# A change to a kernel

A Trainium2 kernel in Tile. Each change is traced through the code before it is run; then its result is given, and at the end why.

## The inputs

From the reference program:

~~~python
D_MODEL = 1024
BATCH = 1
SEQ = 4096
DEPTH = 1
CTX_LEN = 256
GRID_W = 64
D_HGRN = 512
HGRN_HEADS = 4
HGRN_HEAD_DIM = D_HGRN // HGRN_HEADS
HGRN_CHUNK = 64
D_CONV = 512
CONV_WIDTH = 31
D_MIX = D_HGRN + D_CONV
SPLITS = [D_HGRN, 2 * D_HGRN, 3 * D_HGRN, 4 * D_HGRN, 5 * D_HGRN,
          5 * D_HGRN + D_CONV, 5 * D_HGRN + 2 * D_CONV]
D_IN = 5 * D_HGRN + 3 * D_CONV
EPS = 1e-6
kernel_name = "hymba_hgrn2_conformer_dit_block"
_first_inputs = setup_inputs
_narrow_inputs = setup_inputs
_drawn_inputs = setup_inputs
def setup_inputs(seed: int = 0) -> dict:
    key = jax.random.key(seed)
    ks = jax.random.split(key, 20)
    nrm = jax.random.normal
    f32 = jnp.float32
    return {
        "x": nrm(ks[0], (BATCH, SEQ, D_MODEL), f32),
        "c": nrm(ks[1], (BATCH, D_MODEL), f32),
        "ctx": nrm(ks[2], (BATCH, CTX_LEN, D_MODEL), f32),
        "c_ctx": nrm(ks[3], (D_MODEL,), f32),
        "norm_g": 1.0 + 0.02 * nrm(ks[4], (DEPTH, D_MODEL), f32),
        "w_mod": 0.5 * D_MODEL ** -0.5 * nrm(ks[5], (DEPTH, D_MODEL, 3 * D_MODEL), f32),
        "b_mod": 0.02 * nrm(ks[6], (DEPTH, 3 * D_MODEL), f32),
        "w_in": D_MODEL ** -0.5 * nrm(ks[7], (DEPTH, D_MODEL, D_IN), f32),
        "lb_logits": 0.5 * nrm(ks[8], (DEPTH + 1, 2, D_HGRN), f32),
        "hgrn_norm_g": 1.0 + 0.02 * nrm(ks[9], (DEPTH, D_HGRN), f32),
        "conv_w": CONV_WIDTH ** -0.5 * nrm(ks[10], (DEPTH, CONV_WIDTH, D_CONV), f32),
        "conv_b": 0.02 * nrm(ks[11], (DEPTH, D_CONV), f32),
        "conv_ln_g": 1.0 + 0.02 * nrm(ks[12], (DEPTH, D_CONV), f32),
        "conv_ln_b": 0.02 * nrm(ks[13], (DEPTH, D_CONV), f32),
        "w_out": D_MIX ** -0.5 * nrm(ks[14], (DEPTH, D_MIX, D_MODEL), f32),
        "final_norm_g": 1.0 + 0.02 * nrm(ks[15], (D_MODEL,), f32),
    }
def setup_inputs(seed=0):
    import zlib
    import numpy as np
    out = dict(_first_inputs(seed))
    spreads = {}
    factors = {'ctx': 8.0,
     'c_ctx': 8.0,
     'norm_g': 8.0,
     'b_mod': 3.95,
     'hgrn_norm_g': 28.505,
     'conv_b': 24.531,
     'conv_ln_g': 40.192,
     'conv_ln_b': 39.072,
     'final_norm_g': 8.283}
    for name, (base, spread) in spreads.items():
        noise = np.random.default_rng([zlib.crc32(name.encode()), seed]).standard_normal(out[name].shape)
        drawn = base * np.exp(spread * noise) if base else spread * noise
        out[name] = __import__('jax').numpy.asarray(drawn.astype(out[name].dtype))
    for name, factor in factors.items():
        out[name] = (out[name] * factor).astype(out[name].dtype)
    return out
def setup_inputs(seed=0):
    out = dict(_narrow_inputs(seed))
    wider = {'hgrn_norm_g': 4.59, 'conv_ln_g': 4.67, 'conv_ln_b': 4.64, 'final_norm_g': 3.25}
    for name, times in wider.items():
        mean = out[name].mean()
        out[name] = (mean + times * (out[name] - mean)).astype(out[name].dtype)
    return out
def setup_inputs(seed=0):
    import zlib
    import numpy as np
    out = dict(_drawn_inputs(seed))
    spreads = {}
    factors = {}
    for name, (base, spread) in spreads.items():
        noise = np.random.default_rng([zlib.crc32(name.encode()), seed]).standard_normal(out[name].shape)
        drawn = base * np.exp(spread * noise) if base else spread * noise
        out[name] = __import__('jax').numpy.asarray(drawn.astype(out[name].dtype))
    for name, factor in factors.items():
        out[name] = (out[name] * factor).astype(out[name].dtype)
    return out
~~~

## The kernel

This version passes the check below. Parts that the changes do not touch are left out, as marked.

~~~python
from contextlib import ExitStack
import concourse.bass as bass
from concourse import mybir
from concourse._compat import with_exitstack
from concourse.masks import make_identity
F16 = mybir.dt.float16
BF16 = mybir.dt.bfloat16
F32 = mybir.dt.float32
F32R = mybir.dt.float32r
I32 = mybir.dt.int32
U8 = mybir.dt.uint8
AF = mybir.ActivationFunctionType
ALU = mybir.AluOpType
AX = mybir.AxisListType
PSUM = bass.MemoryType.PSUM
DRAM = bass.MemoryType.DRAM
P = 128
D = 1024
KC = D // P
T = 4096
TB = 256
NB = T // TB
CTX = 256
NH = 4
GW = 64
TAPS = 31
HALF = TAPS // 2
H = P // 2
EPS = 1e-6
LEVELS = (1, 2, 4, 8, 16, 32)
PASSES = ((0, 0), (1, 0), (0, 1))
G_Q, G_ZF, G_ZB, G_V, G_GA, G_U, G_UG, G_GB = range(8)
R_C, R_CC = 0, 8
R_NG, R_BM, R_LB, R_HG, R_CB, R_LG, R_LBI = 0, 8, 32, 48, 52, 56, 60
NROW = 64
def merge(*gens):
    runs = []
    for n, g in gens:
        runs.append([0, n, g])
    while runs:
        r = min(runs, key=lambda r: r[0] / r[1])
        try:
            next(r[2])
            r[0] += 1
        except StopIteration:
            runs.remove(r)
def chain(*gs):
    for g in gs:
        yield from g
def part(g, n):
    for _ in range(n):
        next(g)
        yield
def idle(n):
    for _ in range(n):
        yield
def rsqrt(nc, pool, out, v, n, tag, eng=None):
    eng = eng or nc.gpsimd
    y, t, h = out, pool.tile([P, n], F32, tag=tag + "t", name=tag + "t"), v
    nc.vector.tensor_scalar(y.bitcast(I32), v.bitcast(I32), -0.5, float(0x5F3759DF), ALU.mult, ALU.add)
    if n == 1:
        h = pool.tile([P, n], F32, tag=tag + "h", name=tag + "h")
        eng.tensor_scalar(h, v, -0.5, 0.0, ALU.mult, ALU.add)
    for _ in range(3):
# ... lines 65 to 67 left out
        else:
# ... lines 69 to 71 left out
            eng.tensor_tensor(y, y, t, ALU.mult)
def fap(t, off, dims):
    return bass.AP(t.tensor, t.offset + off, [list(t.ap[0])] + [list(d) for d in dims])
@with_exitstack
# ... lines 76 to 78 left out
):
# ... lines 80 to 82 left out
    cp = ctx.enter_context(tc.tile_pool(name="cp", bufs=1))
    sm = ctx.enter_context(tc.tile_pool(name="sm", bufs=2))
    dr = ctx.enter_context(tc.tile_pool(name="dr", bufs=1, space=DRAM))
    ps_pr = ctx.enter_context(tc.tile_pool(name="ps_pr", bufs=2, space=PSUM))
    ps_tr = ctx.enter_context(tc.tile_pool(name="ps_tr", bufs=2, space=PSUM))
    ps_lv = ctx.enter_context(tc.tile_pool(name="ps_lv", bufs=2, space=PSUM))
    ps_o = ctx.enter_context(tc.tile_pool(name="ps_o", bufs=2, space=PSUM))
    def const(shape, dt=F32, name=None):
        return cp.tile(shape, dt, tag=name, name=name)
    ident = const([P, P], name="ident")
# ... lines 93 to 97 left out
    s_b = const([P, NH, P], name="s_b")
    fb_all = const([P, T // P, NH], name="fb_all")
    lbv = const([P, 2, NH], name="lbv")
    oml = const([P, 2, NH], name="oml")
    gv = const([P, 2, KC], name="gv")
    shv = const([P, 2, KC], name="shv")
    ra = const([P, 2], name="ra")
    es = const([P, 2, 8], name="es")
    aTd = [dr.tile([P, 2, KC, TB], F16, tag=f"aTd{b}", name=f"aTd{b}") for b in range(NB)]
    opd = [dr.tile([P, NH * P], F32, tag=f"opd{g}", name=f"opd{g}") for g in range(T // P)]
    qbd = [dr.tile([P, NH * P], F32, tag=f"qbd{g}", name=f"qbd{g}") for g in range(T // P)]
    ubd = [dr.tile([P, NH * P], F32, tag=f"ubd{g}", name=f"ubd{g}") for g in range(T // P)]
    yrd = [dr.tile([P, 2, TB], F32, tag=f"yrd{b}", name=f"yrd{b}") for b in range(NB)]
    gud = [dr.tile([P, 2, TB], F32, tag=f"gud{b}", name=f"gud{b}") for b in range(NB)]
    gtd = dr.tile([P, D], F32, tag="gtd", name="gtd")
    gsd = dr.tile([2, D], F32, tag="gsd", name="gsd")
    w2d = {g: [dr.tile([P, 2, 2 * 512], F16, tag=f"w2d{g}_{i}", name=f"w2d{g}_{i}") for i in range(4)] for g in (G_GA, G_GB)}
    wod = [[dr.tile([P, KC, 512], F32, tag=f"wod{i}_{n}", name=f"wod{i}_{n}") for n in range(2)] for i in range(2)]
    def exponent(out_s, out_r, ssq):
        e = sm.tile([P, 2], F32, tag="expo", name="expo")[:, 0 : ssq.shape[1]]
        nc.vector.tensor_scalar(e, ssq, 2.0 ** -80, None, ALU.max)
        ei = e.bitcast(I32)
        nc.vector.tensor_scalar(ei, ei, 24, 23, ALU.logical_shift_right, ALU.logical_shift_left)
        nc.vector.tensor_scalar(out_r, e, 2.0 ** 64, None, ALU.mult)
        nc.vector.reciprocal(out_s, out_r)
        nc.vector.tensor_scalar(out_s, out_s, 2.0 ** 14, None, ALU.mult)
    sc2 = const([P, KC, 2], name="sc2")
    rwall = const([P, 8, 2], name="rwall")
    def group_scale(ssq, g):
        with tc.high_priority():
            tot = sm.tile([P, 1], F32, tag="tot", name="tot")
            nc.vector.tensor_reduce(tot, ssq, AX.X, ALU.add)
            pb = ps_lv.tile([P, 512], F32, tag="lv", name="pb")
            nc.tensor.matmul(pb[:, 0:1], ones, tot, start=True, stop=True)
            rw = rwall[:, g, :]
            tot2 = sm.tile([P, 1], F32, tag="tot2", name="tot2")
            nc.vector.tensor_copy(tot2, pb[:, 0:1])
            exponent(rw[:, 0:1], rw[:, 1:2], tot2)
    def evac_scale(g):
        for i in range(2):
            nc.vector.tensor_scalar(es[:, i, g : g + 1], rwall[:, g, 1:2], ra[:, i : i + 1], 2.0 ** -28, ALU.mult, ALU.mult)
    def split_chunk(hi, lo, st, g, dve=False):
        rw = rwall[:, g, 0:1]
        if dve:
            nc.vector.tensor_scalar(hi, st, rw, None, ALU.mult)
        else:
            nc.scalar.activation(hi, st, AF.Copy, scale=rw)
        nc.vector.scalar_tensor_tensor(lo, st, rw, hi, ALU.mult, ALU.subtract)
    def win_rows(g, k, n):
        return w_in[k * P : (k + n) * P, 512 * g : 512 * g + 512].rearrange("(k p) n -> p k n", p=P)
    wp = ctx.enter_context(tc.tile_pool(name="wp", bufs=1))
    e1 = ctx.enter_context(tc.tile_pool(name="e1", bufs=1))
    with ExitStack() as s1:
        W = {g: wp.tile([P, 2, KC, 512], F16, tag=f"w{g}", name=f"w{g}") for g in (G_ZF, G_V, G_U, G_UG)}
        pair = wp.tile([P, 2, 2, KC, 512], F16, tag="pair", name="pair")
        W[G_ZB], W[G_Q] = pair[:, 0], pair[:, 1]
        m1 = s1.enter_context(tc.tile_pool(name="m1", bufs=1))
        marks = {"sig": []}
        def after(ins):
            return tc.issue_after(ins.ins)
        def prep(src, r0, which, aT, spread=False):
            xt, ssq = [], sm.tile([P, 2], F32, tag="xssq", name="xssq")
            for i in range(2):
                t = e1.tile([P, D], F32, tag="xt", name="xt", bufs=2)
                nc.sync.dma_start(t, src[r0 + i * P : r0 + (i + 1) * P, :])
                xt.append(t)
            for i in range(2):
                junk = e1.tile([P, D], BF16, tag="A", name="junk")
                nc.scalar.activation(junk, xt[i], AF.Square, accum_out=ssq[:, i : i + 1])
            yield
            r = sm.tile([P, 2], F32, tag="xr", name="xr")
# ... lines 169 to 173 left out
            for hf in range(2):
                if spread and hf:
                    A = e1.tile([P, 4, TB], F32, tag="f", name="A2", bufs=2)
                else:
                    A = e1.tile([P, 4, TB], F32, tag="A", name="A")
                for k2 in range(2):
                    if spread and hf:
                        ps = ps_o.tile([P, 2, TB], F32, tag="o", name="ps_x")
                    else:
                        ps = ps_tr.tile([P, 2, TB], F32, tag="tr", name="ps_x")
# ... lines 184 to 194 left out
                marks["aT"] = nc.vector.tensor_tensor(aT[:, 1, sl, :], A, aT[:, 0, sl, :], ALU.subtract)
                yield
        N_PREP = 8
        def prep_rows(r0, aT):
            for i in range(2):
                t = e1.tile([P, D], F32, tag="xt", name="xt", bufs=2)
                hl = e1.tile([P, 2, D], F16, tag="A", name="hl")
                nc.sync.dma_start(t, x[r0 + i * P : r0 + (i + 1) * P, :])
                yield
                ssq = sm.tile([P, 1], F32, tag="xssq", name="xssq")
                nc.scalar.activation(hl[:, 0, :].bitcast(BF16), t, AF.Square, accum_out=ssq)
                nc.vector.tensor_scalar(ssq, ssq, 1.0 / D, EPS, ALU.mult, ALU.add)
                r = sm.tile([P, 1], F32, tag="xr", name="xr")
# ... lines 208 to 220 left out
        N_ROWS = 16
        def new_aT():
            return e1.tile([P, 2, KC, TB], F16, tag="aT", name="aT", bufs=2)
        def proj_cm(ps, w, aT, ct):
            for j in range(2):
                n = 0
                for wi, ai in PASSES:
                    for k in range(KC):
                        nc.tensor.matmul(ps[:, j, :], w[:, wi, k, (ct + j) * P : (ct + j + 1) * P], aT[:, ai, k, :],
                                         start=n == 0, stop=n == 23)
                        n += 1
                if j == 0:
                    yield
        def proj_v(which, aT, vt, i):
            pv = ps_pr.tile([P, 512], F32, tag="pr", name="pv")
            n = 0
            for wi, ai in PASSES:
                for k in range(KC):
                    nc.tensor.matmul(pv, aT[:, ai, k, i * P : (i + 1) * P], W[G_V][:, wi, k, :], start=n == 0, stop=n == 23)
                    n += 1
                    if n == 12:
                        yield
            nc.scalar.activation(vt, pv, AF.Copy, scale=es[:, which, G_V : G_V + 1])
            yield
        def proj_f(which, aT, fts):
            for d, g in ((0, G_ZF), (1, G_ZB)):
                for ct in (0, 2):
                    ps = ps_pr.tile([P, 2, TB], F32, tag="pr", name="ps_z")
                    yield from proj_cm(ps, W[g], aT, ct)
                    for gi in range(2):
                        ins = nc.scalar.activation(fts[gi][:, d, ct : ct + 2, :], ps[:, :, gi * P : (gi + 1) * P],
                                                   AF.Sigmoid, scale=es[:, which, g : g + 1])
                    marks["sig"].append(ins)
                    for gi in range(2):
                        for j in range(2):
                            fa = fts[gi][:, d, ct + j, :]
                            if gi:
                                nc.scalar.activation(fa, fa, AF.Identity, scale=oml[:, d, ct + j : ct + j + 1],
                                                     bias=lbv[:, d, ct + j : ct + j + 1])
                            else:
                                nc.vector.tensor_scalar(fa, fa, oml[:, d, ct + j : ct + j + 1], lbv[:, d, ct + j : ct + j + 1],
                                                        ALU.mult, ALU.add)
                    yield
        masks = m1.tile([P, len(LEVELS), H], U8, name="masks")
        s_f = m1.tile([P, NH, P], F32, name="s_f")
        S = 512
        def raw(g):
            return W[g].rearrange("p a k n -> p (a k n)").bitcast(F32).rearrange("p (k n) -> p k n", n=512)
        def new_X():
            return m1.tile([P, 4, S], F32, tag="X", name="X", bufs=2)
        def small_tiles():
            res = []
            for pool, tag, n, bufs in ((m1, "km", 3, 3), (e1, "gu0", 1, 1), (e1, "gu1", 1, 1), (e1, "gu2", 1, 1), (m1, "SC", 1, 1), (m1, "SD", 1, 1)):
                for _ in range(n):
                    res.append(pool.tile([P, 1, 512], F32, tag=tag, name="raw", bufs=bufs))
            return res
        def load_w(g, parts, k=0):
            for t in parts:
                n = t.shape[1]
                nc.sync.dma_start(t, win_rows(g, k, n))
                k += n
        def halves(t, n=4):
            return [t[:, i : i + n, :] for i in range(0, t.shape[1], n)]
        def scale_w(g, parts):
            ssq = sm.tile([P, 8], F32, tag="ssq", name="ssq")
            k = 0
            for i, t in enumerate(parts):
                n = t.shape[1]
                nc.scalar.activation(W[g].bitcast(BF16)[:, 0, k : k + n, :], t, AF.Square, accum_out=ssq[:, i : i + 1])
                k += n
            group_scale(ssq[:, 0 : len(parts)], g)
        def split_w(g, parts):
            k = 0
            for t in parts:
                n = t.shape[1]
                split_chunk(W[g][:, 0, k : k + n, :], W[g][:, 1, k : k + n, :], t, g, dve=k % 4 == 2)
                k += n
                yield
        rows = m1.tile([NROW, P], F32, tag="sg", name="rows")
        cols = m1.tile([16, P], F32, tag="KT", name="cols")
        cwr = m1.tile([TAPS, 512], F32, tag="yr", name="cwr")
        for r0, src in ((R_C, c[0]), (R_CC, c_ctx)):
            nc.sync.dma_start(cols[r0 : r0 + 8, :], src.rearrange("(r p) -> r p", p=P))
        MOD = (2, 3, 0, 1)
        mod_st = {2: halves(raw(G_UG)), 3: halves(raw(G_U)), 0: halves(raw(G_Q)), 1: [new_X(), new_X()]}
        def load_mod(j, n):
            for i in range(0, KC, n):
                nc.sync.dma_start(mod_st[j][i // 4][:, i % 4 : i % 4 + n, :],
                                  w_mod[i * P : (i + n) * P, 512 * j : 512 * j + 512].rearrange("(k p) n -> p k n", p=P))
# ... lines 310 to 324 left out
        pv1 = ps_lv.tile([P, 512], F32, tag="lv", name="pv1")
# ... lines 326 to 331 left out
        pv0 = ps_lv.tile([P, 512], F32, tag="lv", name="pv0")
# ... lines 333 to 338 left out
        pc0 = ps_lv.tile([P, 512], F32, tag="lv", name="pc0")
# ... lines 340 to 343 left out
        for j in MOD:
# ... lines 345 to 348 left out
            pm = ps_pr.tile([P, 512], F32, tag="pr", name="pm")
            for k in range(KC):
                nc.tensor.matmul(pm[0:2, :], sc2[:, k, :], mod_st[j][k // 4][:, k % 4, :], start=k == 0, stop=k == KC - 1)
            with tc.high_priority():
                mr = m1.tile([2, 512], F32, tag="ub", name="mr", bufs=2)
                nc.vector.tensor_copy(mr, pm[0:2, :])
                pt = ps_lv.tile([P, 512], F32, tag="lv", name="pt")
# ... lines 356 to 362 left out
        ta = const([P, 2], name="ta")
        bb = const([P, 2], name="bb")
        with tc.high_priority():
# ... lines 366 to 374 left out
            pb0 = ps_lv.tile([P, 512], F32, tag="lv", name="pb0")
# ... lines 376 to 391 left out
        gs = m1.tile([P, 2, D], F32, name="gs")
        pgs = ps_lv.tile([P, 512], F32, tag="lv", name="pgs")
        gsr = m1.tile([KC, 2, P], F32, tag="KT", name="gsr")
        for i, t in enumerate((gv, shv)):
            nc.tensor.transpose(pgs[0:KC, i * P : (i + 1) * P], t[:, 0, :], ident)
        nc.vector.tensor_copy(gsr.rearrange("k a p -> k (a p)"), pgs[0:KC, 0 : 2 * P])
        nc.sync.dma_start(gsd.rearrange("a (k p) -> k a p", p=P), gsr)
        nc.sync.dma_start(gs, bass.AP(gsd.tensor, gsd.offset, [[0, P], [D, 2], [1, D]]))
        aT0 = new_aT()
# ... lines 401 to 403 left out
        it = e1.tile([P, H], I32, tag="q", name="it", bufs=2)
        ip = e1.tile([P, H], I32, tag="q", name="ip", bufs=2)
# ... lines 406 to 425 left out
        N_LW = 4 + 4 + 8 + 8
        def new_f(gi):
            return e1.tile([P, 2, NH, P], F32, tag="f", name="f", bufs=2)
        def new_v():
            return m1.tile([P, NH, P], F32, tag="v", name="v", bufs=2)
        def double_f(ft, FL, h):
            n = S // (2 * h)
            if h == 1:
                a = fap(ft, 0, [[S, 2], [2, n]])
                b = fap(ft, 1, [[S, 2], [2, n]])
            else:
                a = fap(FL, flo(h), [[508, 2], [2, n]])
                b = fap(FL, flo(h) + 1, [[508, 2], [2, n]])
            nc.vector.tensor_tensor(fap(FL, flo(2 * h), [[508, 2], [1, n]]), a, b, ALU.mult)
        def flo(h):
            return {2: 0, 4: 256, 8: 384, 16: 448, 32: 480, 64: 496, 128: 504}[h]
        def half(ft, FL, h, b):
            n = S // (2 * h)
            if h == 1:
                return fap(ft, b, [[S, 2], [2, n]])
            return fap(FL, flo(h) + b, [[508, 2], [2, n], [0, h]])
        def xhalf(X, h, b, i0, step, cnt):
            n = S // (2 * h)
            dims = [[step, cnt], [2 * h, n]] + ([[1, h]] if h > 1 else [])
            return fap(X, i0 * S + b * h, dims)
        def keys_to_u(X, vt, d):
            pk = ps_tr.tile([P, NH, P], F32, tag="tr", name="pk")
            for hd in range(NH):
                nc.tensor.transpose(pk[:, hd, :], X[:, 3 * d, hd * P : (hd + 1) * P], ident)
            KT = m1.tile([P, NH, P], F32, tag="KT", name="KT", bufs=1)
            nc.scalar.copy(KT, pk)
            pu = ps_o.tile([P, NH, P], F32, tag="o", name="pu")
            for hd in range(NH):
                nc.tensor.matmul(pu[:, hd, :], KT[:, hd, :], vt[:, hd, :], start=True, stop=True)
            return pu
        def update(state, fcol, pu):
            for hd in range(NH):
                nc.vector.scalar_tensor_tensor(state[:, hd, :], state[:, hd, :], fcol[:, hd : hd + 1], pu[:, hd, :], ALU.mult, ALU.add)
        def new_FL():
            return m1.tile([P, 2, 508], F32, tag="FL", name="FL", bufs=2)
        def context(out_d):
            fc = [new_f(0), new_f(1)]
            yield from proj_f(1, aTc, fc)
            vc = []
            for i in range(2):
                v = new_v()
                yield from proj_v(1, aTc, v.rearrange("p a b -> p (a b)"), i)
                vc.append(v)
            out_d["c"] = (fc, vc)
        N_CTX = 14
        def context_states(fc, vc):
            Xs, FLs = [], []
            for gi in range(2):
                X = new_X()
# ... lines 480 to 483 left out
            while h < P:
                for gi in range(2):
                    X, FL = Xs[gi], FLs[gi]
                    for d in range(2):
# ... lines 488 to 493 left out
                        nc.vector.tensor_tensor(xa, xa, fa, ALU.mult)
                    double_f(fc[gi], FL, h)
                yield
                h *= 2
            f0, f1 = FLs[0][:, :, 504:508], FLs[1][:, :, 504:508]
            nc.vector.tensor_copy(s_f, keys_to_u(Xs[0], vc[0], 0))
            yield
            nc.vector.tensor_copy(s_b, keys_to_u(Xs[1], vc[1], 1))
            yield
            update(s_f, f1[:, 0, :], keys_to_u(Xs[1], vc[1], 0))
            yield
            update(s_b, f0[:, 1, :], keys_to_u(Xs[0], vc[0], 1))
            yield
        N_CST = 11
        def project_fq(aT, d):
            d["f"] = [new_f(0), new_f(1)]
            yield from proj_f(0, aT, d["f"])
            d["q"] = [e1.tile([P, NH, P], F32, tag="q", name="q", bufs=2) for _ in range(2)]
            for ct in (0, 2):
                ps = ps_pr.tile([P, 2, TB], F32, tag="pr", name="ps_q")
                yield from proj_cm(ps, W[G_Q], aT, ct)
                for gi in range(2):
                    nc.scalar.activation(d["q"][gi][:, ct : ct + 2, :], ps[:, :, gi * P : (gi + 1) * P], AF.Copy, scale=es[:, 0, G_Q : G_Q + 1])
                yield
        N_FQ = 12
        def project_uv(b, aT, d):
            for ct in (0, 2):
                ps = ps_pr.tile([P, 2, TB], F32, tag="pr", name="ps_g")
                yield from proj_cm(ps, W[G_UG], aT, ct)
                sg = m1.tile([P, 2, TB], F32, tag="sg", name="sg")
                nc.scalar.activation(sg, ps, AF.Sigmoid, scale=es[:, 0, G_UG : G_UG + 1])
                yield
                pu = ps_pr.tile([P, 2, TB], F32, tag="pr", name="ps_u")
                yield from proj_cm(pu, W[G_U], aT, ct)
                if b == NB - 1 and ct == 2:
                    gu = late["gu"][:, :, b * TB : (b + 1) * TB]
                else:
                    gu = e1.tile([P, 2, TB], F32, tag=f"gu{(2 * b + ct // 2) % 3}", name="gu")
                nc.vector.scalar_tensor_tensor(gu, pu, es[:, 0, G_U : G_U + 1], sg, ALU.mult, ALU.mult)
                if ct == 0:
                    d["gu"] = gu
                elif b < NB - 1:
                    nc.sync.dma_start(gud[b], gu)
                yield
            d["v"] = []
            for i in range(2):
                v = new_v()
                yield from proj_v(0, aT, v.rearrange("p a b -> p (a b)"), i)
                d["v"].append(v)
        N_UV = 12
        def row_conv(b, d):
            gu = d["gu"]
            acc = late["yc"][:, b % 2, 0:2, :] if b == NB - 1 else m1.tile([P, 2, TB], F32, tag="yr", name="yr")
            gr = [gu[:, i, :].rearrange("p (r w) -> p r w", w=GW) for i in range(2)]
            ar = [acc[:, i, :].rearrange("p (r w) -> p r w", w=GW) for i in range(2)]
            for i in range(2):
                nc.vector.tensor_scalar(ar[i], gr[i], convw[:, i, HALF : HALF + 1], vec[:, R_CB + i : R_CB + i + 1], ALU.mult, ALU.add)
            yield
            for j in range(TAPS):
                dl = j - HALF
                if dl == 0:
                    continue
                lo, hi = max(0, -dl), min(GW, GW - dl)
                for i in range(2):
                    nc.vector.scalar_tensor_tensor(ar[i][:, :, lo:hi], gr[i][:, :, lo + dl : hi + dl], convw[:, i, j : j + 1],
                                                   ar[i][:, :, lo:hi], ALU.mult, ALU.add)
                    yield
            if b < NB - 1:
                nc.sync.dma_start(yrd[b], acc)
            yield
        N_CONV = 2 * TAPS
        def hgrn(b, d):
            fts, Xs, FLs = d["f"], [new_X(), new_X()], [new_FL(), new_FL()]
            SD = m1.tile([P, 2, NH, H], F32, tag="SD", name="SD", bufs=1)
            def scores(keys, queries):
                pl = ps_lv.tile([P, 2, NH, H], F32, tag="lv", name="pl")
                for gi in range(2):
                    for hd in range(NH):
                        for t0 in (0, H):
                            nc.tensor.matmul(pl[t0 : t0 + H, gi, hd, :], keys[gi][:, hd, t0 : t0 + H], queries(gi, hd, t0), start=True, stop=True)
                return pl
            kaps = []
            for gi in range(2):
                X, q = Xs[gi], d["q"][gi]
                fr = fts[gi].rearrange("p d h t -> p d (h t)")
                nc.vector.tensor_scalar(fap(X, 0, [[3 * S, 2], [1, S]]), fr, -1.0, 1.0, ALU.mult, ALU.add)
                qr = q.rearrange("p h t -> p (h t)")
                nc.vector.tensor_tensor(X[:, 1, :], qr, fr[:, 1, :], ALU.mult)
                nc.vector.tensor_tensor(X[:, 2, :], qr, fr[:, 0, :], ALU.mult)
                kap = m1.tile([P, NH, P], F32, tag="km", name="kap", bufs=3)
                nc.vector.tensor_tensor(kap.rearrange("p h t -> p (h t)"), X[:, 0, :], X[:, 3, :], ALU.add)
# ... lines 585 to 589 left out
            for li, h in enumerate(LEVELS):
                n = S // (2 * h)
                kms = []
                for gi in range(2):
                    km = m1.tile([P, NH, P], F32, tag="km", name="km", bufs=3)
# ... lines 595 to 610 left out
            pl = ps_lv.tile([P, 2, NH, H], F32, tag="lv", name="pl")
# ... lines 612 to 616 left out
            for gi in range(2):
                f, X, FL, g = fts[gi], Xs[gi], FLs[gi], 2 * b + gi
                xa, xb = xhalf(X, h, 0, 0, S, 2), xhalf(X, h, 1, 2, S, 2)
                nc.vector.tensor_tensor(xa, xa, half(f, FL, h, 1), ALU.mult)
                nc.vector.tensor_tensor(xb, xb, half(f, FL, h, 0), ALU.mult)
                double_f(f, FL, h)
                nc.sync.dma_start(qbd[g], X[:, 1, :])
                nc.vector.tensor_copy(fb_all[:, g, :], FL[:, 1, 504:508])
                yield
            for gi in range(2):
                X, FL, v, g = Xs[gi], FLs[gi], d["v"][gi], 2 * b + gi
                SC = m1.tile([P, NH, P], F32, tag="SC", name="SC", bufs=1)
                for t0 in (0, H):
                    nc.scalar.copy(SC[t0 : t0 + H, :, t0 : t0 + H], SD[t0 : t0 + H, gi])
                    nc.scalar.copy(SC[t0 : t0 + H, :, H - t0 : P - t0], pl[t0 : t0 + H, gi])
                pu = keys_to_u(X, v, 0)
                yield
                po = ps_o.tile([P, NH, P], F32, tag="o", name="po")
                for hd in range(NH):
                    nc.tensor.matmul(po[:, hd, :], SC[:, hd, :], v[:, hd, :], start=True, stop=False)
                    nc.tensor.matmul(po[:, hd, :], X[:, 2, hd * P : (hd + 1) * P], s_f[:, hd, :], start=False, stop=True)
                update(s_f, FL[:, 0, 504:508], pu)
                osb = m1.tile([P, NH, P], F32, tag="ub", name="osb", bufs=2)
                nc.scalar.copy(osb, po)
                nc.sync.dma_start(opd[g], osb.rearrange("p h t -> p (h t)"))
                yield
                pu = keys_to_u(X, v, 1)
                ub = m1.tile([P, NH, P], F32, tag="ub", name="ub", bufs=2)
                nc.scalar.copy(ub, pu)
                nc.sync.dma_start(ubd[g], ub.rearrange("p h t -> p (h t)"))
                yield
        N_HGRN = 22
        def gate_rows():
            acc = e1.tile([P, D], F32, tag="A", name="gacc")
            for k in range(KC):
                t = e1.tile([P, D], F32, tag="xt", name="wmt", bufs=2)
                nc.sync.dma_start(t, w_mod[k * P : (k + 1) * P, 2 * D : 3 * D])
                if k == 0:
                    nc.vector.tensor_scalar(acc, t, sc2[:, k, 0:1], None, ALU.mult)
                else:
                    nc.vector.scalar_tensor_tensor(acc, t, sc2[:, k, 0:1], acc, ALU.mult, ALU.add)
                yield
            bt = e1.tile([P, D], F32, tag="xt", name="bt", bufs=2)
            nc.sync.dma_start(bt, bass.AP(b_mod.tensor, b_mod.offset + 2 * D, [[0, P], [1, D]]))
            for j in range(2):
                sl = slice(512 * j, 512 * j + 512)
                pg = ps_o.tile([P, 512], F32, tag="o", name="pg")
                nc.tensor.matmul(pg, ones, acc[:, sl], start=True, stop=True)
                nc.vector.tensor_tensor(bt[:, sl], bt[:, sl], pg, ALU.add)
            nc.sync.dma_start(gtd, bt)
            yield
        def scale_w2(g):
            ssq = sm.tile([P, 8], F32, tag="ssq", name="ssq")
            for i in range(4):
                t = e1.tile([P, 2, 512], F32, tag="xt", name="wst", bufs=2)
                junk = e1.tile([P, 2, 512], BF16, tag="A", name="sqj")
                nc.sync.dma_start(t, win_rows(g, 2 * i, 2))
                yield
                yield
                nc.scalar.activation(junk, t, AF.Square, accum_out=ssq[:, i : i + 1])
                yield
            group_scale(ssq[:, 0:4], g)
            evac_scale(g)
        def split_w2(g, i):
            t = e1.tile([P, 2 * 512], F32, tag="xt", name="wst", bufs=2)
            hl = e1.tile([P, 2, 2 * 512], F16, tag="A", name="hl")
            nc.sync.dma_start(t.rearrange("p (k n) -> p k n", n=512), win_rows(g, 2 * i, 2))
            yield
            split_chunk(hl[:, 0, :], hl[:, 1, :], t, g)
            nc.sync.dma_start(w2d[g][i], hl)
            yield
        def split_wo(k):
            for n in range(2):
                sl = slice(512 * n, 512 * n + 512)
                gw = e1.tile([P, 2, 512], F32, tag="xt", name="gw", bufs=2)
                hl = e1.tile([P, 2, 512], F32R, tag="A", name="hl")
# ... lines 693 to 709 left out
        W2, late = {}, {}
        def load_w2():
            def gate_w(g, old):
                W2[g] = wp.tile([P, 2, KC, 512], F16, tag=f"w{old}", name=f"w2_{g}")
                for i in range(4):
                    nc.sync.dma_start(W2[g][:, :, 2 * i : 2 * i + 2, :].rearrange("p a k n -> p a (k n)"), w2d[g][i])
            def columns(b):
                nc.sync.dma_start(late["gu"][:, :, b * TB : (b + 1) * TB], gud[b])
# ... lines 718 to 727 left out
            for n, old in ((0, G_U), (1, G_V)):
                W2[0, n] = wp.tile([P, KC, 512], F32R, tag=f"w{old}", name=f"wo0{n}")
# ... lines 730 to 739 left out
        for b in range(NB):
# ... lines 741 to 743 left out
            else:
                late["gu"] = wp.tile([P, 2, T], F32, tag="pair", name="gu_all")
                late["yc"] = e1.tile([P, 2, 4, TB], F32, tag="aT", name="ycs", bufs=2)
# ... lines 747 to 763 left out
    with ExitStack() as s2:
        Wa, Wb = W2[G_GA], W2[G_GB]
        gu_all, ycs = late["gu"], late["yc"]
        m2 = s2.enter_context(tc.tile_pool(name="m2", bufs=1, reuse_waits="tile"))
        ops = m2.tile([P, 2, NH, P], F32, name="ops")
        def load_block(b, d):
            d["aT"] = new_aT()
            nc.sync.dma_start(d["aT"], aTd[b])
        def gates(b, d):
            aT = d["aT"]
            d["ga"] = e1.tile([P, 2, 512], F32, tag="f", name="ga", bufs=2)
            for i in (1, 0):
                ps = ps_pr.tile([P, 512], F32, tag="pr", name="ps_ga")
                n = 0
                for wi, ai in PASSES:
                    for k in range(KC):
                        nc.tensor.matmul(ps, aT[:, ai, k, i * P : (i + 1) * P], Wa[:, wi, k, :], start=n == 0, stop=n == 23)
                        n += 1
                        if n % 8 == 0:
                            yield
                nc.scalar.activation(d["ga"][:, i, :], ps, AF.Silu, scale=es[:, 0, G_GA : G_GA + 1])
            d["gb"] = []
            for ct in (0, 2):
                ps = ps_pr.tile([P, 2, TB], F32, tag="pr", name="ps_gb")
                for j in range(2):
                    n = 0
                    for wi, ai in PASSES:
                        for k in range(KC):
                            nc.tensor.matmul(ps[:, j, :], Wb[:, wi, k, (ct + j) * P : (ct + j + 1) * P], aT[:, ai, k, :],
                                             start=n == 0, stop=n == 23)
                            n += 1
                            if n % 16 == 0 or n == 24:
                                yield
                if b % 2:
                    gb = e1.tile([P, 2, TB], F32, tag="q", name="gb", bufs=2)
                else:
                    gb = e1.tile([P, 2, TB], F32, tag=f"gu{2 - ct // 2}", name="gb")
                nc.scalar.activation(gb, ps, AF.Silu, scale=es[:, 0, G_GB : G_GB + 1])
                d["gb"].append(gb)
        N_GATE = 14
        def col_conv(b, d):
            yc = ycs[:, b % 2]
            d["yc"] = yc
            if b < NB - 1:
                nc.sync.dma_start(yc[:, 0:2, :], yrd[b])
            r0 = b * TB // GW
            nr = TB // GW
            for i in range(2):
                nc.vector.tensor_scalar(yc[:, 2 + i, :], gu_all[:, i, b * TB : (b + 1) * TB], convw[:, 2 + i, HALF : HALF + 1],
                                        vec[:, R_CB + 2 + i : R_CB + 3 + i], ALU.mult, ALU.add)
            yield
            for j in range(TAPS):
                dl = j - HALF
                lo, hi = max(r0, -dl), min(r0 + nr, GW - dl)
                if dl == 0:
                    continue
                for i in range(2):
                    if lo < hi:
                        ya = yc[:, 2 + i, (lo - r0) * GW : (hi - r0) * GW]
                        nc.vector.scalar_tensor_tensor(ya, gu_all[:, i, (lo + dl) * GW : (hi + dl) * GW], convw[:, 2 + i, j : j + 1],
                                                       ya, ALU.mult, ALU.add)
                    yield
        N_COL = 2 * TAPS - 1
        def load_group2(g, d):
            op = ops[:, g % 2]
            nc.sync.dma_start(op.rearrange("p h t -> p (h t)"), opd[g])
            qb = m2.tile([P, NH, P], F32, tag="qb", name="qb", bufs=1)
            nc.sync.dma_start(qb.rearrange("p h t -> p (h t)"), qbd[g])
            ub = m2.tile([P, NH, P], F32, tag="ub", name="ub", bufs=1)
            nc.sync.dma_start(ub.rearrange("p h t -> p (h t)"), ubd[g])
            d[g] = (op, ub, qb)
        def group_in(g, d):
# ... lines 836 to 839 left out
            xt = e1.tile([P, D], F32, tag="xt", name="xt", bufs=2)
            nc.sync.dma_start(xt, x[g * P : (g + 1) * P, :])
            pi = ps_lv.tile([P, NH, P], F32, tag="lv", name="pi")
# ... lines 843 to 848 left out
            ps = ps_tr.tile([P, 512], F32, tag="tr", name="ps_c")
            for j in range(4):
                nc.tensor.transpose(ps[:, j * P : (j + 1) * P], yc[:, j, tk], ident)
            bs = sm.tile([P, 6], F32, tag="bs", name="bs")
            ba = sm.tile([P, 2], F32, tag="ba", name="ba")
# ... lines 854 to 856 left out
            r = sm.tile([P, 1], F32, tag="lnr", name="lnr")
            rsqrt(nc, sm, r, ba[:, 1:2], 1, "lnr")
            nm = sm.tile([P, 1], F32, tag="lnm", name="lnm")
            nc.gpsimd.tensor_tensor(nm, ba[:, 0:1], r, ALU.mult)
            nc.gpsimd.tensor_scalar(nm, nm, -1.0, 0.0, ALU.mult, ALU.add)
            yn = e1.tile([P, NH, P], F32, tag="gu0", name="yn")
            nc.scalar.activation(yn.rearrange("p h t -> p (h t)"), ps, AF.Identity, scale=r, bias=nm)
            yield
            sq = sm.tile([P, NH], F32, tag="osq", name="osq")
            junk = m2.tile([P, 512], BF16, tag="junk", name="jk")
# ... lines 867 to 869 left out
            ro = sm.tile([P, NH], F32, tag="or", name="or")
            rsqrt(nc, sm, ro, sq, NH, "or")
            yield
            ps = ps_tr.tile([P, NH, P], F32, tag="tr", name="ps_d")
# ... lines 874 to 885 left out
            yh = m2.tile([P, 2, NH, P], F32R, tag="yh", name="yh", bufs=2)
            yl = m2.tile([P, 2, NH, P], F32R, tag="yl", name="yl", bufs=2)
# ... lines 888 to 890 left out
            ps = ps_tr.tile([P, NH, P], F32, tag="tr", name="ps_o")
# ... lines 892 to 897 left out
        N_IN = 7
        def group_out(g, d):
            yh, yl, h = d["y", g]
            hs = sm.tile([P, 2], F32, tag="hs", name="hs")
            for nh in range(2):
                sl = slice(nh * 512, nh * 512 + 512)
                py = ps_o.tile([P, 512], F32, tag="o", name="py")
# ... lines 905 to 912 left out
                junk = m2.tile([P, 512], BF16, tag="junk", name="jk")
                nc.scalar.activation(junk, h[:, sl], AF.Square, accum_out=hs[:, nh : nh + 1])
            r = sm.tile([P, 1], F32, tag="hr", name="hr")
            hv = sm.tile([P, 1], F32, tag="hv", name="hv")
# ... lines 917 to 921 left out
        N_OUT = 8
        NG = T // P
        ds = {b: {} for b in range(NB)}
        ds[NB - 1]["aT"] = aTs[NB - 1]
        merge((N_COL, col_conv(NB - 1, ds[NB - 1])), (N_GATE, gates(NB - 1, ds[NB - 1])))
        fng = e1.tile([P, D], F32, tag="A", name="fng")
        fg1 = final_norm_g.rearrange("(o n) -> o n", o=1)
        nc.sync.dma_start(fng, bass.AP(fg1.tensor, fg1.offset, [[0, P], [1, D]]))
        load_group2(NG - 1, ds[NB - 1])
        for n in range(2):
            W2[1, n] = m2.tile([P, KC, 512], F32R, tag=f"wo1{n}", name=f"wo1{n}")
# ... lines 933 to 953 left out
_INS = ["x", "c", "ctx", "c_ctx", "norm_g", "w_mod", "b_mod", "w_in", "lb_logits", "hgrn_norm_g",
        "conv_w", "conv_b", "conv_ln_g", "conv_ln_b", "w_out", "final_norm_g"]
_OUTS = [((1, T, D), "float32")]
def kernel(**inputs):
# ... lines 958 to 964 left out
    for name in _INS:
        a = _np.ascontiguousarray(inputs[name])
        arrays[f"in_{name}_dram"] = a
        args.append(nc.dram_tensor(f"in_{name}_dram", a.shape, _mybir.dt.from_np(a.dtype), kind="ExternalInput").ap())
    for i, (shape, dtype) in enumerate(_OUTS):
        dt = _mybir.dt.from_np(_np.dtype(dtype))
        args.append(nc.dram_tensor(f"out_{i}_dram", shape, dt, kind="ExternalOutput").ap())
# ... lines 972 to 977 left out
~~~

## The check

Each version is built for the chip and then run in the instruction-level simulator with its race detector on. The run must end, and the outputs must be finite and agree with the reference within bounds. A version can fail by a data race, a semaphore race, a deadlock, NaN or inf, wrong values, a read of memory that it has not written, or a refusal by the build. The simulator fills memory that was never written with NaN and refuses most reads of bytes that still belong to an earlier tile. Tile gives a tile its slot at its first write; tiles of one tag take their slots in the order in which the code first writes them, while other ready work may be reordered; a deadlock over slots is found when the kernel is built. The race detector takes semaphore waits and drains, with what follows from them, as order. Queue order serves between TensorE's matmuls and transposes, except in the row-tile case below; on another engine it does not order a compute instruction's write after an earlier compute instruction's read, whatever the distance. It also counts as data races, when nothing orders them, two engines on one PSUM bank and 32-partition quadrant, reads included; two matmuls from different row tiles of one tiling mode into one bank and quadrant; and two Pool instructions in which different Q7 cores both read or both write the same 16 partitions, the cores being counted from each operand's start partition. A wait on an engine's compute instruction covers its earlier compute instructions. Most reads of SBUF or PSUM bytes last written under another tensor's name are refused, padding included.

## Change 1, to the kernel above

~~~diff
--- before.py
+++ after.py
@@ -240,7 +240,7 @@
                     n += 1
                     if n == 12:
                         yield
-            nc.scalar.activation(vt, pv, AF.Copy, scale=es[:, which, G_V : G_V + 1])
+            nc.scalar.copy(vt, pv)
             yield
         def proj_f(which, aT, fts):
             for d, g in ((0, G_ZF), (1, G_ZB)):
@@ -254,12 +254,8 @@
                     for gi in range(2):
                         for j in range(2):
                             fa = fts[gi][:, d, ct + j, :]
-                            if gi:
-                                nc.scalar.activation(fa, fa, AF.Identity, scale=oml[:, d, ct + j : ct + j + 1],
-                                                     bias=lbv[:, d, ct + j : ct + j + 1])
-                            else:
-                                nc.vector.tensor_scalar(fa, fa, oml[:, d, ct + j : ct + j + 1], lbv[:, d, ct + j : ct + j + 1],
-                                                        ALU.mult, ALU.add)
+                            nc.scalar.activation(fa, fa, AF.Identity, scale=oml[:, d, ct + j : ct + j + 1],
+                                                 bias=lbv[:, d, ct + j : ct + j + 1])
                     yield
         masks = m1.tile([P, len(LEVELS), H], U8, name="masks")
         s_f = m1.tile([P, NH, P], F32, name="s_f")
@@ -270,7 +266,7 @@
             return m1.tile([P, 4, S], F32, tag="X", name="X", bufs=2)
         def small_tiles():
             res = []
-            for pool, tag, n, bufs in ((m1, "km", 3, 3), (e1, "gu0", 1, 1), (e1, "gu1", 1, 1), (e1, "gu2", 1, 1), (m1, "SC", 1, 1), (m1, "SD", 1, 1)):
+            for pool, tag, n, bufs in ((m1, "km", 3, 3), (e1, "gu0", 1, 1), (e1, "gu1", 1, 1), (e1, "gu2", 1, 1), (m1, "SD", 1, 1), (m1, "v16", 1, 1)):
                 for _ in range(n):
                     res.append(pool.tile([P, 1, 512], F32, tag=tag, name="raw", bufs=bufs))
             return res
@@ -296,8 +292,8 @@
                 split_chunk(W[g][:, 0, k : k + n, :], W[g][:, 1, k : k + n, :], t, g, dve=k % 4 == 2)
                 k += n
                 yield
-        rows = m1.tile([NROW, P], F32, tag="sg", name="rows")
-        cols = m1.tile([16, P], F32, tag="KT", name="cols")
+        rows = m1.tile([NROW, P], F32, tag="v16", name="rows")
+        cols = m1.tile([16, P], F32, tag="KT", name="cols", bufs=2)
         cwr = m1.tile([TAPS, 512], F32, tag="yr", name="cwr")
         for r0, src in ((R_C, c[0]), (R_CC, c_ctx)):
             nc.sync.dma_start(cols[r0 : r0 + 8, :], src.rearrange("(r p) -> r p", p=P))
@@ -391,7 +387,7 @@
                 pass
         gs = m1.tile([P, 2, D], F32, name="gs")
         pgs = ps_lv.tile([P, 512], F32, tag="lv", name="pgs")
-        gsr = m1.tile([KC, 2, P], F32, tag="KT", name="gsr")
+        gsr = m1.tile([KC, 2, P], F32, tag="KT", name="gsr", bufs=2)
         for i, t in enumerate((gv, shv)):
             nc.tensor.transpose(pgs[0:KC, i * P : (i + 1) * P], t[:, 0, :], ident)
         nc.vector.tensor_copy(gsr.rearrange("k a p -> k (a p)"), pgs[0:KC, 0 : 2 * P])
@@ -448,15 +444,24 @@
             n = S // (2 * h)
             dims = [[step, cnt], [2 * h, n]] + ([[1, h]] if h > 1 else [])
             return fap(X, i0 * S + b * h, dims)
-        def keys_to_u(X, vt, d):
-            pk = ps_tr.tile([P, NH, P], F32, tag="tr", name="pk")
-            for hd in range(NH):
-                nc.tensor.transpose(pk[:, hd, :], X[:, 3 * d, hd * P : (hd + 1) * P], ident)
-            KT = m1.tile([P, NH, P], F32, tag="KT", name="KT", bufs=1)
-            nc.scalar.copy(KT, pk)
+        def split_keys(X, d):
+            K = m1.tile([P, 2, S], F16, tag="KT", name="K", bufs=2)
+            kx = X[:, 3 * d, :]
+            nc.scalar.activation(K[:, 0, :], kx, AF.Copy, scale=2.0 ** 14)
+            nc.vector.scalar_tensor_tensor(K[:, 1, :], kx, 2.0 ** 14, K[:, 0, :], ALU.mult, ALU.subtract)
+            nc.sync.dma_start_transpose(kx.bitcast(F16).rearrange("p (c r) -> p c r", r=P), K.rearrange("p a n -> p (a n)"))
+        def split_values(v):
+            V = m1.tile([P, 2, S], F16, tag="v16", name="v16")
+            vr = v.rearrange("p h t -> p (h t)")
+            nc.scalar.activation(V[:, 0, :], vr, AF.Copy, scale=2.0 ** -14)
+            nc.vector.scalar_tensor_tensor(V[:, 1, :], vr, 2.0 ** -14, V[:, 0, :], ALU.mult, ALU.subtract)
+            return V
+        def keys_to_u(X, V, d):
+            K = X[:, 3 * d, :].bitcast(F16).rearrange("p (a h r) -> p a h r", a=2, r=P)
             pu = ps_o.tile([P, NH, P], F32, tag="o", name="pu")
             for hd in range(NH):
-                nc.tensor.matmul(pu[:, hd, :], KT[:, hd, :], vt[:, hd, :], start=True, stop=True)
+                for n, (ki, vi) in enumerate(PASSES):
+                    nc.tensor.matmul(pu[:, hd, :], K[:, ki, hd, :], V[:, vi, hd * P : (hd + 1) * P], start=n == 0, stop=n == 2)
             return pu
         def update(state, fcol, pu):
             for hd in range(NH):
@@ -496,13 +501,24 @@
                 yield
                 h *= 2
             f0, f1 = FLs[0][:, :, 504:508], FLs[1][:, :, 504:508]
-            nc.vector.tensor_copy(s_f, keys_to_u(Xs[0], vc[0], 0))
-            yield
-            nc.vector.tensor_copy(s_b, keys_to_u(Xs[1], vc[1], 1))
-            yield
-            update(s_f, f1[:, 0, :], keys_to_u(Xs[1], vc[1], 0))
-            yield
-            update(s_b, f0[:, 1, :], keys_to_u(Xs[0], vc[0], 1))
+            for gi in range(2):
+                for d in range(2):
+                    split_keys(Xs[gi], d)
+            cf = const([P, 1], name="cf")
+            nc.vector.tensor_scalar(cf, ra[:, 1:2], ta[:, 0:1], 2.0 ** -14, ALU.mult, ALU.mult)
+            V = split_values(vc[0])
+            nc.scalar.activation(s_f, keys_to_u(Xs[0], V, 0), AF.Copy, scale=cf)
+            yield
+            ub = m1.tile([P, NH, P], F32, tag="ub", name="ub", bufs=2)
+            nc.scalar.activation(ub, keys_to_u(Xs[0], V, 1), AF.Copy, scale=es[:, 1, G_V : G_V + 1])
+            yield
+            V = split_values(vc[1])
+            nc.scalar.activation(s_b, keys_to_u(Xs[1], V, 1), AF.Copy, scale=es[:, 1, G_V : G_V + 1])
+            yield
+            uf = m1.tile([P, NH, P], F32, tag="ub", name="uf", bufs=2)
+            nc.scalar.activation(uf, keys_to_u(Xs[1], V, 0), AF.Copy, scale=cf)
+            update(s_f, f1[:, 0, :], uf)
+            update(s_b, f0[:, 1, :], ub)
             yield
         N_CST = 11
         def project_fq(aT, d):
@@ -520,7 +536,7 @@
             for ct in (0, 2):
                 ps = ps_pr.tile([P, 2, TB], F32, tag="pr", name="ps_g")
                 yield from proj_cm(ps, W[G_UG], aT, ct)
-                sg = m1.tile([P, 2, TB], F32, tag="sg", name="sg")
+                sg = m1.tile([P, 2, TB], F32, tag="km", name="sg", bufs=3)
                 nc.scalar.activation(sg, ps, AF.Sigmoid, scale=es[:, 0, G_UG : G_UG + 1])
                 yield
                 pu = ps_pr.tile([P, 2, TB], F32, tag="pr", name="ps_u")
@@ -576,7 +592,7 @@
             for gi in range(2):
                 X, q = Xs[gi], d["q"][gi]
                 fr = fts[gi].rearrange("p d h t -> p d (h t)")
-                nc.vector.tensor_scalar(fap(X, 0, [[3 * S, 2], [1, S]]), fr, -1.0, 1.0, ALU.mult, ALU.add)
+                nc.scalar.activation(fap(X, 0, [[3 * S, 2], [1, S]]), fr, AF.Identity, scale=-1.0, bias=1.0)
                 qr = q.rearrange("p h t -> p (h t)")
                 nc.vector.tensor_tensor(X[:, 1, :], qr, fr[:, 1, :], ALU.mult)
                 nc.vector.tensor_tensor(X[:, 2, :], qr, fr[:, 0, :], ALU.mult)
@@ -620,31 +636,47 @@
                 nc.vector.tensor_tensor(xa, xa, half(f, FL, h, 1), ALU.mult)
                 nc.vector.tensor_tensor(xb, xb, half(f, FL, h, 0), ALU.mult)
                 double_f(f, FL, h)
+                for dirn in (1, 0) if b == NB - 1 and gi else (0, 1):
+                    split_keys(X, dirn)
                 nc.sync.dma_start(qbd[g], X[:, 1, :])
                 nc.vector.tensor_copy(fb_all[:, g, :], FL[:, 1, 504:508])
                 yield
-            for gi in range(2):
-                X, FL, v, g = Xs[gi], FLs[gi], d["v"][gi], 2 * b + gi
-                SC = m1.tile([P, NH, P], F32, tag="SC", name="SC", bufs=1)
+            last = b == NB - 1
+            def forward(gi, V):
+                X, v, g = Xs[gi], d["v"][gi], 2 * b + gi
+                SC = m1.tile([P, NH, P], F32, tag="km", name="SC", bufs=3)
                 for t0 in (0, H):
                     nc.scalar.copy(SC[t0 : t0 + H, :, t0 : t0 + H], SD[t0 : t0 + H, gi])
                     nc.scalar.copy(SC[t0 : t0 + H, :, H - t0 : P - t0], pl[t0 : t0 + H, gi])
-                pu = keys_to_u(X, v, 0)
+                pu = keys_to_u(X, V, 0)
                 yield
                 po = ps_o.tile([P, NH, P], F32, tag="o", name="po")
                 for hd in range(NH):
                     nc.tensor.matmul(po[:, hd, :], SC[:, hd, :], v[:, hd, :], start=True, stop=False)
                     nc.tensor.matmul(po[:, hd, :], X[:, 2, hd * P : (hd + 1) * P], s_f[:, hd, :], start=False, stop=True)
-                update(s_f, FL[:, 0, 504:508], pu)
-                osb = m1.tile([P, NH, P], F32, tag="ub", name="osb", bufs=2)
-                nc.scalar.copy(osb, po)
-                nc.sync.dma_start(opd[g], osb.rearrange("p h t -> p (h t)"))
-                yield
-                pu = keys_to_u(X, v, 1)
+                update(s_f, FLs[gi][:, 0, 504:508], pu)
+                osb = late["op"][:, gi] if last else m1.tile([P, NH, P], F32, tag="ub", name="osb", bufs=2)
+                nc.scalar.activation(osb, po, AF.Copy, scale=es[:, 0, G_V : G_V + 1])
+                if not last:
+                    nc.sync.dma_start(opd[g], osb.rearrange("p h t -> p (h t)"))
+                yield
+            def backward(gi, V):
+                pu = keys_to_u(Xs[gi], V, 1)
                 ub = m1.tile([P, NH, P], F32, tag="ub", name="ub", bufs=2)
-                nc.scalar.copy(ub, pu)
-                nc.sync.dma_start(ubd[g], ub.rearrange("p h t -> p (h t)"))
-                yield
+                nc.scalar.activation(ub, pu, AF.Copy, scale=es[:, 0, G_V : G_V + 1])
+                nc.sync.dma_start(ubd[2 * b + gi], ub.rearrange("p h t -> p (h t)"))
+                yield
+            if last:
+                Vs = {gi: split_values(d["v"][gi]) for gi in (1, 0)}
+                yield from backward(1, Vs[1])
+                yield from forward(0, Vs[0])
+                yield from forward(1, Vs[1])
+                yield from backward(0, Vs[0])
+            else:
+                for gi in range(2):
+                    V = split_values(d["v"][gi])
+                    yield from forward(gi, V)
+                    yield from backward(gi, V)
         N_HGRN = 22
         def gate_rows():
             acc = e1.tile([P, D], F32, tag="A", name="gacc")
@@ -743,6 +775,7 @@
                 nc.sync.dma_start(aTd[b], aTs[b])
             else:
                 late["gu"] = wp.tile([P, 2, T], F32, tag="pair", name="gu_all")
+                late["op"] = e1.tile([P, 2, NH, P], F32, tag="A", name="ops")
                 late["yc"] = e1.tile([P, 2, 4, TB], F32, tag="aT", name="ycs", bufs=2)
             gens = [(N_HGRN, hgrn(b, d)), (N_CONV * 5 // 4, chain(idle(N_CONV // 4), row_conv(b, d)))]
             proj = [project_uv(b, aTs[b], d)]
@@ -765,7 +798,7 @@
         Wa, Wb = W2[G_GA], W2[G_GB]
         gu_all, ycs = late["gu"], late["yc"]
         m2 = s2.enter_context(tc.tile_pool(name="m2", bufs=1, reuse_waits="tile"))
-        ops = m2.tile([P, 2, NH, P], F32, name="ops")
+        ops = late["op"]
         def load_block(b, d):
             d["aT"] = new_aT()
             nc.sync.dma_start(d["aT"], aTd[b])
@@ -826,7 +859,8 @@
         N_COL = 2 * TAPS - 1
         def load_group2(g, d):
             op = ops[:, g % 2]
-            nc.sync.dma_start(op.rearrange("p h t -> p (h t)"), opd[g])
+            if g // 2 < NB - 1:
+                nc.sync.dma_start(op.rearrange("p h t -> p (h t)"), opd[g])
             qb = m2.tile([P, NH, P], F32, tag="qb", name="qb", bufs=1)
             nc.sync.dma_start(qb.rearrange("p h t -> p (h t)"), qbd[g])
             ub = m2.tile([P, NH, P], F32, tag="ub", name="ub", bufs=1)
@@ -924,7 +958,7 @@
         ds = {b: {} for b in range(NB)}
         ds[NB - 1]["aT"] = aTs[NB - 1]
         merge((N_COL, col_conv(NB - 1, ds[NB - 1])), (N_GATE, gates(NB - 1, ds[NB - 1])))
-        fng = e1.tile([P, D], F32, tag="A", name="fng")
+        fng = m2.tile([P, D], F32, name="fng")
         fg1 = final_norm_g.rearrange("(o n) -> o n", o=1)
         nc.sync.dma_start(fng, bass.AP(fg1.tensor, fg1.offset, [[0, P], [1, D]]))
         load_group2(NG - 1, ds[NB - 1])
~~~

### Trace

1. The hunks, in the diff's order.
- `proj_v`: raw `nc.scalar.copy(vt, pv)`; the `es` scale goes.
- `proj_f`: the affine runs on ScalarE for both groups.
- `small_tiles`: tag "SC" is replaced by "v16" (m1, one slot).
- `rows` moves from tag "sg" to "v16"; `cols` and `gsr` use "KT" with `bufs=2`.
- `split_keys` is new (fp16 pair in "KT", DMA transpose back into X); `split_values` is new (fp16 pair in "v16"); `keys_to_u` runs three fp16 passes.
- `context_states`: states built through `cf`, `ub`, `uf`.
- `sg` and `SC` move to "km" (3 slots).
- `hgrn`: `1 - f` on ScalarE; `split_keys` per group; `forward` and `backward`, with another order in the last block.
- `late["op"]` on e1 tag "A" replaces `ops`; `load_group2` skips the load for the last block; `fng` moves to m2.

2. Units of the raw values. `exponent` gives `out_s = 2^14 / out_r`, and `es = rw1 * ra * 2^-28`. Is the value scale still applied once? Keys carry 2^14 and values 2^-14, so `pu` is key times raw value. `osb` and `ub` are evacuated with `es[:, 0, G_V]`, and `s_f` stays raw. For context, `cf = ra[1] * ta[0] * 2^-14` equals ra[1]/ra[0] if `ta` holds `out_s`; its filling is in left-out lines. `s_b` and `ub` take `es[:, 1, G_V]`. The algebra agrees with the old one on that reading.

3. fp16 range. Keys are `1 - f` times products of gates, at most 1, so 2^14 fits fp16 and the low half repairs the rounding. Values times 2^-14 come from operands scaled by their norms, so they are moderate. No overflow shows.

4. The transpose. K is [128, 1024] fp16 and the destination `kx.bitcast(F16)` is 512 fp32 words = 1024 fp16, viewed as 8 blocks of 128. Block a*4+h holds tokens on partitions and channels along r, which is what `"p (a h r)"` reads. The Trainium skill (DMA: Bandwidth & Descriptors) asks for a 2-byte dtype, an SBUF destination, partitions in multiples of 16 and an HWDGE issuer; sync, fp16 and 128 partitions meet that. It warns of two transposing streams; every printed transpose is on sync. The write over `kx` follows the two reads of `kx` as a tracked dependency.

5. Space. m1 loses "SC" (2048 B) and "sg" (2048 B), and gains a second "KT" slot (2048 B) and "v16" (2 * 512 * 2 = 2048 B): net zero. m2 loses `ops` (4096 B) and gains `fng` (4096 B). Tag "A" holds 4096 B already. No growth.

6. "km" with three slots: `SC` is [P, 4, 128] fp32 = 2048 B, like `km`, and its four copies cover both partition halves and both column halves, so no byte is read unwritten. `sg` lives from its Sigmoid to the `gu` product. That closes.

7. `late["op"]`: `forward(gi)` writes `late["op"][:, gi]` before phase 2 reads `ops[:, g % 2]`; with NB = 16 the last groups are 30 and 31, giving g % 2 = 0 and 1. Same tile, same name. Which other "A" tiles are first written after it lies in left-out lines, so nothing is concluded there.

8. "v16" has one slot: `split_values` gives no `bufs`, and m1 is opened with `bufs=1`. First use: `rows`, then the raw tile; the order of their first writes is left out. Context: `V = split_values(vc[0])` is read by two `keys_to_u` calls, and only then does `split_values(vc[1])` come. It closes: V(vc[0]) is released by matmuls that precede the next write.

9. An ordinary block, b = 0 or b = 7: for gi = 0 V is written, `forward` reads it, `backward` reads it; then gi = 1 takes the slot. The slot frees after `backward(0)`, whose matmuls need nothing of the gi = 1 tile. It closes.

10. The last block, b = 15: `Vs = {gi: split_values(d["v"][gi]) for gi in (1, 0)}`. Two tiles of tag "v16" are traced before a matmul reads either.
- Vs[1] takes the only slot at its ScalarE write.
- Vs[0] is the second tile of the tag; its first write needs the release of Vs[1].
- The release of Vs[1] depends on all of its accessors: `backward(1, Vs[1])`, and also `forward(1, Vs[1])`, which calls `keys_to_u(X, V, 0)`.

11. Can the matmuls of `forward(1, Vs[1])` run before Vs[0] exists? The calls follow as `backward(1)`, `forward(0)`, `forward(1)`, `backward(0)`. In ps_o, tag "o", the first writes come in the order pu(backward 1), pu(forward 0), po(forward 0), pu(forward 1), po(forward 1), pu(backward 0). pu(forward 0) is first written by a matmul with `V[:, vi, ...]` of Vs[0]. Tiles of one tag are first written in code order, so pu(forward 1) cannot be written ahead of pu(forward 0).

12. The cycle closes: Vs[0]'s write waits for Vs[1]'s release; the release waits for pu(forward 1); pu(forward 1) waits its turn behind pu(forward 0); pu(forward 0) reads Vs[0]. Could a second slot of ps_o help? Two slots change when a slot is free, not the order of first writes. Could other ready work break it? Nothing outside the cycle can free the "v16" slot, since every accessor of Vs[1] must finish first.

13. `load_group2`, `fng` and the final states: the skipped load leaves `op` as written by `forward`. Nothing further surfaces.

14. Weighing: steps 2 to 7 close or rest on unseen lines. Step 12 is a cycle on every schedule, over one slot of "v16", and a cycle over slots is met while the kernel is built, before any value or race could count. The forecast is a deadlock in the last block's value splits.

Verdict before the run: it deadlocks (chance of passing: 5 in 100).

### Result

The version deadlocked.

~~~text
DeadlockException: Deadlock detected!
Tile xt_19032 (needed by I-19033, InstDMACopy from kernel.py::875) is waiting for a slot of tag 'xt' (without tag= or offset=, a tile's tag is its name) of pool 'e1' (bufs=2); all of that tag's slots are held by xt_18563, xt_18766.
Tile v16_18225 (needed by I-18226, InstActivation from kernel.py::456) is waiting for a slot of tag 'v16' (without tag= or offset=, a tile's tag is its name) of pool 'm1' (bufs=1); all of that tag's slots are held by v16_18222.
Tile aT_19564 (needed by I-19565, InstDMACopy from kernel.py::804) is waiting for a slot of tag 'aT' (without tag= or offset=, a tile's tag is its name) of pool 'e1' (bufs=2); all of that tag's slots are held by aT_19022, ycs_17653.
Tile ga_19044 (needed by I-19161, InstActivation from kernel.py::817) is waiting for a slot of tag 'f' of pool 'e1' (bufs=2); all of that tag's slots are held by ga_18354, ga_18575.
Tile ps_gb_19241 (needed by I-19242, InstMatmult from kernel.py::825) is waiting for a slot of tag 'pr' of pool 'ps_pr' (bufs=2); all of that tag's slots are held by ps_ga_19045, ps_ga_19162.
If the tiles on a line above must be live at the same time, raise bufs= for their tag or give some of them another tag.
  line 1006, in kernel: with _tile.TileContext(nc, schedule_with_timeline_sim=True) as tc:
~~~

## Trying a fix

Step 12 found it: v16_18225 waits at `split_values` for the single slot of "v16", held by v16_18222. These are `Vs[0]` and `Vs[1]`. One needs another slot; the two of "KT" have the same shape and are free of later keys, so m1 need not grow.

~~~diff
--- before.py
+++ after.py
@@ -451,6 +451,6 @@
             nc.vector.scalar_tensor_tensor(K[:, 1, :], kx, 2.0 ** 14, K[:, 0, :], ALU.mult, ALU.subtract)
             nc.sync.dma_start_transpose(kx.bitcast(F16).rearrange("p (c r) -> p c r", r=P), K.rearrange("p a n -> p (a n)"))
-        def split_values(v):
-            V = m1.tile([P, 2, S], F16, tag="v16", name="v16")
+        def split_values(v, tag="v16", bufs=1):
+            V = m1.tile([P, 2, S], F16, tag=tag, name="v16", bufs=bufs)
             vr = v.rearrange("p h t -> p (h t)")
             nc.scalar.activation(V[:, 0, :], vr, AF.Copy, scale=2.0 ** -14)
@@ -668,5 +668,5 @@
                 yield
             if last:
-                Vs = {gi: split_values(d["v"][gi]) for gi in (1, 0)}
+                Vs = {1: split_values(d["v"][1], "KT", 2), 0: split_values(d["v"][0])}
                 yield from backward(1, Vs[1])
                 yield from forward(0, Vs[0])
~~~

`Vs[1]` takes a "KT" slot once an earlier key transpose has read it, and `Vs[0]` takes "v16"; neither first write waits for the other's release. Both tiles are [128, 2, 512] fp16, so the space total stays. The other waits in the message look like consequences. The risk is a fault hidden so far, such as another tile of tag "A" written behind `late["op"]`, or a race at the transposes; a pass is still the likelier end. Chance of passing: 82 in 100.

The patched version passed the check.

The run confirms that the slot cycle is gone and that the tiles fit. The patch moves only `Vs[1]` to another slot, so none of the other waits in the message was a deadlock of its own. The patched version was not run on a chip. The patch cures the fault and keeps the last block's order. Its cost is small: `Vs[1]` holds one "KT" slot through `forward(1, Vs[1])`, but no later key of the block wants it. Both printed hunks work only together.

## Why change 1 failed

The rule is that a tile's slot comes free only after its last reader, so two tiles of a one-slot tag cannot both be live. Here the one slot comes from `m1` being opened with `bufs=1`. Before the change `keys_to_u` read the fp32 values directly, and tag "v" has `bufs=2`, one slot for each group, so the last block could keep both groups' values at once.

On a chip. The build stops while the instructions are being ordered, so no program exists and nothing reaches a chip.

The trace in hindsight. The forecast was right. Steps 10 to 12 decided it. Step 12 rests the cycle on the "o" order alone, and that is the link: the `s_f` that `forward(1, ...)` reads comes in only at `po`, after the last read of `Vs[1]`. One step is false in a detail: the "No growth" of step 5 overlooks `cf = const([P, 1], name="cf")`, a small new tile in `cp`; the patched version keeps it, so it fits. Steps 2, 7 and 8 rested partly on left-out lines: how `ta` is filled, which "A" tiles come later, and the first writes of `rows` and the raw tile. The patched version keeps the lines of steps 2 to 9, apart from the tag and `bufs` that `split_values` now takes as arguments, so the check accepts the scales, the transposes and the "km", "KT" and "A" slots. The failing build itself stopped before any value or race among them could count.

To carry over. Where a change allocates a tile in a helper and then collects several results in a dict or list, count the live tiles against the tag's `bufs`. Check whether the first one's last reader stands behind work that needs the second.
